# A change to a kernel

A Trainium2 kernel in Tile. Each change is traced through the code before it is run; then its result is given, and at the end why.

## The inputs

From the reference program:

~~~python
D_MODEL = 1024
BATCH = 1
SEQ = 256
DEPTH = 2
CHUNK = 64
N_MEM = 256
EPS = 1e-6
ROPE_BASE = 10000.0
MAX_POS_OFFSET = 16384
RET_HEADS = 4
RET_DK = 96
RET_DV = 96
RET_QK = RET_HEADS * RET_DK
RET_VW = RET_HEADS * RET_DV
HG_HEADS = 4
HG_DK = 128
HG_DV = 96
HG_QK = HG_HEADS * HG_DK
HG_VW = HG_HEADS * HG_DV
LRU_WIDTH = 256
LRU_BLOCKS = 4
LRU_BW = LRU_WIDTH // LRU_BLOCKS
CONV_W = 4
LRU_C = 8.0
D_IN = 2 * RET_QK + 2 * RET_VW + 2 * HG_QK + 2 * HG_VW + 2 * LRU_WIDTH
D_MIX = RET_VW + HG_VW + LRU_WIDTH
X_HEADS = 4
X_HD = D_MODEL // X_HEADS
D_FF = 2816
kernel_name = "hymba_ret_hgrn2_rglru_macaron_encoder"
F32 = jnp.float32
~~~

The reference program's inputs, by name, type and shape:

~~~text
x: float32 [1, 256, 1024]
mem: float32 [1, 256, 1024]
positions: int32 [1, 256]
ffn1_norm_g: float32 [2, 1024]
ffn1_w1: float32 [2, 1024, 2816]
ffn1_w3: float32 [2, 1024, 2816]
ffn1_w2: float32 [2, 2816, 1024]
mix_norm_g: float32 [2, 1024]
w_in: float32 [2, 1024, 3840]
ret_gn_g: float32 [2, 384]
hg_lb_param: float32 [2, 512]
hg_norm_g: float32 [2, 384]
lru_conv_w: float32 [2, 4, 256]
lru_conv_b: float32 [2, 256]
lru_wa: float32 [2, 4, 64, 64]
lru_ba: float32 [2, 256]
lru_wx: float32 [2, 4, 64, 64]
lru_bx: float32 [2, 256]
lru_lambda: float32 [2, 256]
w_out: float32 [2, 1024, 1024]
xattn_norm_g: float32 [2, 1024]
xattn_mem_g: float32 [2, 1024]
xattn_wq: float32 [2, 1024, 1024]
xattn_wkv: float32 [2, 1024, 2048]
xattn_wo: float32 [2, 1024, 1024]
ffn2_norm_g: float32 [2, 1024]
ffn2_w1: float32 [2, 1024, 2816]
ffn2_w3: float32 [2, 1024, 2816]
ffn2_w2: float32 [2, 2816, 1024]
final_norm_g: float32 [1024]
~~~

## The kernel

This version passes the check below. Parts that the changes do not touch are left out, as marked.

~~~python
from contextlib import ExitStack
import concourse.bass as bass
import concourse.tile as tile
from concourse import mybir
from concourse._compat import with_exitstack
F32 = mybir.dt.float32
F32R = mybir.dt.float32r
I32 = mybir.dt.int32
AF = mybir.ActivationFunctionType
ALU = mybir.AluOpType
AX = mybir.AxisListType
P = 128
D = 1024
S = 256
KD = D // P
FF = 2816
KF = FF // P
DEPTH = 2
EPS = 1e-6
NH = 4
CW = 256
SPLIT_AHEAD = 3
LOAD_AHEAD = 5
RAW_BUFS = 4
PART_BUFS = 3
E_BUFS = 1
QE_BUFS = 1
C_ID = 0
C_DEC = C_ID + 128
C_SMK = C_DEC + 4 * 256
C_BMK = C_SMK + 192
C_INV = C_BMK + 128
C_COLS = C_INV + 48
PI_LOW = 3.1415925
TWO_PI_PARTS = (6.28125, 0.00193023681640625, 5.066394805908203e-06, 3.968374073792802e-09)
TWO_PI = 6.283185307179586
GELU_C = 0.7978845608028654
SILU = "silu_and_others"
LNEXP = "natural_log_exp_and_others"
NO_SYNC = mybir.DependencyInfo(mybir.DependencyClass.NoSync, mybir.DependencyReason.DATA)
class Weights:
    def __init__(self, tc, pool, specs):
        self.tc, nc = tc, tc.nc
        self.nc, self.pool, self.specs = nc, pool, specs
        self.raw, self.parts = {}, {}
        self.n_load = self.n_split = self.n_take = 0
    def _load(self):
        i = self.n_load
        self.n_load += 1
        ap, k0, nk, c0, _ = self.specs[i]
        t = self.pool.tile([P, 4, CW], F32, name="w_raw", tag="w_raw", bufs=RAW_BUFS)
        self.nc.sync.dma_start(
            out=t[:, 0:nk, :],
            in_=ap[k0 * P:(k0 + nk) * P, c0:c0 + CW].rearrange("(k p) c -> p k c", p=P),
        )
        self.raw[i] = t
    def _split(self):
        nc, i = self.nc, self.n_split
        self.n_split += 1
        nk = self.specs[i][2]
        t = self.raw.pop(i)
        hi = self.pool.tile([P, 4, CW], F32R, name="w_hi", tag="w_hi", bufs=PART_BUFS)
        lo = self.pool.tile([P, 4, CW], F32R, name="w_lo", tag="w_lo", bufs=PART_BUFS)
        nc.scalar.copy(hi[:, 0:nk, :], t[:, 0:nk, :])
        nc.vector.tensor_tensor(
            out=lo[:, 0:nk, :], in0=t[:, 0:nk, :], in1=hi[:, 0:nk, :].bitcast(F32), op=ALU.subtract
        )
        self.parts[i] = (hi, lo)
    def take(self, key):
        i = self.n_take
        self.n_take += 1
        assert self.specs[i][4] == key, (self.specs[i], key)
        with self.tc.high_priority():
            while self.n_load < min(i + LOAD_AHEAD, len(self.specs)):
                self._load()
            while self.n_split < min(i + SPLIT_AHEAD, len(self.specs)):
                self._split()
        return self.parts.pop(i)
IN_COLS = [1536, 1792, 2048, 2304, 2560, 2816, 0, 256, 512, 3328, 3584, 768, 1024, 1280, 3072]
def weight_specs(a):
    out = []
    def gemm(key, w, nk, cs):
        for c in cs:
            for k0 in range(0, nk, 4):
                out.append((w, k0, min(4, nk - k0), c, key))
    for l in range(DEPTH):
        for f in ("ffn1", "ffn2"):
            if f == "ffn2":
                gemm("in", a["w_in"][l], KD, IN_COLS)
                gemm("kv", a["xattn_wkv"][l], KD, range(0, 2 * D, CW))
                gemm("out", a["w_out"][l], KD, range(0, D, CW))
                gemm("q", a["xattn_wq"][l], KD, range(0, D, CW))
                gemm("o", a["xattn_wo"][l], KD, range(0, D, CW))
            for c in range(0, FF, CW):
                gemm("w1", a[f + "_w1"][l], KD, [c])
                gemm("w3", a[f + "_w3"][l], KD, [c])
            gemm("w2", a[f + "_w2"][l], KF, range(0, D, CW))
    return out
@with_exitstack
def trunk(ctx: ExitStack, tc: tile.TileContext, a: dict, out: bass.AP, stop=None, dbg=None):
    nc = tc.nc
    PSUM = bass.MemoryType.PSUM
    const = ctx.enter_context(tc.tile_pool(name="const", bufs=1))
    keep = ctx.enter_context(tc.tile_pool(name="keep", bufs=1))
    wp = ctx.enter_context(tc.tile_pool(name="wp", bufs=1))
    small = ctx.enter_context(tc.tile_pool(name="small", bufs=2))
    ps = ctx.enter_context(tc.tile_pool(name="ps", bufs=4, space=PSUM))
    class Bank:
        def __init__(self, tag, split=None):
            t = ps.tile([P, 512], F32, name=tag, tag=tag, bufs=4)
            self.ap = t if split is None else t.rearrange("p (u s) -> p u s", u=split)
            self.first = None
        def __getitem__(self, i):
            return self.ap[i]
        def mm(self, acc, lhsT, rhs, begin, stop):
            if begin and self.first is not None:
                with tc.issue_after(self.first.ins):
                    nc.tensor.matmul(acc, lhsT, rhs, start=False, stop=stop, skip_group_check=True)
                return
            i = nc.tensor.matmul(acc, lhsT, rhs, start=begin, stop=stop, skip_group_check=True)
            if begin:
                self.first = i
        def mm3(self, acc, lhs, rhs, begin, stop):
            (lh, ll), (rh, rl) = lhs, rhs
            self.mm(acc, lh, rh, begin, False)
            self.mm(acc, lh, rl, False, False)
            self.mm(acc, ll, rh, False, stop)
    class Act:
        def __init__(self):
            self.table = self.load = None
            self.since = []
        def __call__(self, table, **kw):
            if table != self.table:
                self.load, self.table = nc.scalar.preload_act_table_set(table), table
                for i in self.since:
                    tc.add_manual_dep(self.load.ins, i.ins.name, NO_SYNC, reason="table")
                self.since = []
            with tc.issue_after(self.load.ins):
                self.since.append(nc.scalar.activation(**kw))
    act = Act()
    def mm_bank(split=None):
        return Bank("mm", split)
    def aux_bank():
        return ps.tile([P, 512], F32, name="aux", tag="aux", bufs=4)
    start = ctx.enter_context(ExitStack())
    sp = start.enter_context(tc.tile_pool(name="start", bufs=1))
    x_tok = sp.tile([P, 2, D], F32, name="x_tok")
    cst = const.tile([P, C_COLS], F32, name="cst")
    g_rows = sp.tile([KD, P], F32, name="g_rows")
    with tc.high_priority():
        for t in range(2):
            nc.sync.dma_start(out=x_tok[:, t, :], in_=a["x"][0, t * P:(t + 1) * P, :])
        nc.scalar.dma_start(out=cst[:, 0:P], in_=a["c_cst"][:, 0:P])
        nc.scalar.dma_start(out=g_rows, in_=a["ffn1_norm_g"][0].rearrange("(k p) -> k p", p=P))
    ident = cst[:, C_ID:C_ID + P]
    decay = cst[:, C_DEC:C_DEC + 4 * 256].rearrange("p (h c) -> p h c", h=4)
    smask = cst[:, C_SMK:C_SMK + 192].rearrange("p (l t) -> p l t", l=6)
    bmask = cst[:, C_BMK:C_BMK + 128].rearrange("p (b t) -> p b t", b=4)
    invf = cst[:, C_INV:C_INV + 48]
    ones = const.tile([P, P], F32, name="ones")
    nc.vector.memset(ones, 1.0)
    mean_col = const.tile([P, 1], F32, name="mean_col")
    nc.vector.memset(mean_col, 1.0 / D)
    mhalf = const.tile([P, 8], F32, name="mhalf")
    nc.vector.memset(mhalf, -0.5)
    rows = [("ffn1_norm_g", 8), ("mix_norm_g", 8), ("xattn_norm_g", 8), ("xattn_mem_g", 8), ("ffn2_norm_g", 8),
            ("ret_gn_g", 3), ("hg_norm_g", 3), ("hg_lb_param", 4), ("lru_conv_w", 8),
            ("lru_conv_b", 2), ("lru_ba", 2), ("lru_bx", 2), ("lru_lambda", 2)]
    vec_off, n = {}, 0
    for name, k in rows:
        vec_off[name] = (n, k)
        n += k
    NV = n
    vec = [const.tile([P, NV], F32, name=f"vec{l}") for l in range(DEPTH)]
    vec_rows = [small.tile([NV, P], F32, name=f"vec_rows{l}", bufs=1) for l in range(DEPTH)]
    for l in range(DEPTH):
        for name, k in rows:
            src = a[name][l]
            if name == "lru_conv_w":
                src = src.rearrange("w (k p) -> (w k) p", p=P)
            else:
                src = src.rearrange("(k p) -> k p", p=P)
            o = vec_off[name][0]
            nc.gpsimd.dma_start(out=vec_rows[l][o:o + k, :], in_=src)
    def turn_vectors():
        for l in range(DEPTH):
            tp = aux_bank()
            nc.tensor.transpose(tp[:, 0:NV], vec_rows[l][:, :], ident[0:NV, 0:NV])
            nc.vector.tensor_copy(vec[l], tp[:, 0:NV])
    def col(l, name, i=None):
        o, k = vec_off[name]
        return vec[l][:, o:o + k] if i is None else vec[l][:, o + i:o + i + 1]
    xT = keep.tile([P, KD, S], F32, name="xT")
    W = Weights(tc, wp, weight_specs(a))
    def rsqrt_col(dst, src, n, scale=None):
        if scale is None:
            nc.vector.tensor_scalar(out=dst, in0=src, scalar1=EPS, scalar2=None, op0=ALU.add)
        else:
            nc.vector.tensor_scalar(out=dst, in0=src, scalar1=scale, scalar2=EPS, op0=ALU.mult, op1=ALU.add)
        nc.gpsimd.tensor_tensor(out=dst, in0=dst, in1=mhalf[:, 0:n], op=ALU.pow)
    def split(hi, lo, src, scale=None):
        if scale is None:
            nc.scalar.copy(hi, src)
            nc.vector.tensor_tensor(out=lo, in0=src, in1=hi.bitcast(F32), op=ALU.subtract)
        else:
            nc.scalar.activation(out=hi, in_=src, func=AF.Copy, scale=scale)
            nc.vector.scalar_tensor_tensor(
                out=lo, in0=src, scalar=scale, in1=hi.bitcast(F32), op0=ALU.mult, op1=ALU.subtract)
    def gemm_w(key, nk, x, accs):
        xh, xl = x
        for k0 in range(0, nk, 4):
            wh, wl = W.take(key)
            for m, (bank, acc) in enumerate(accs):
                for k in range(min(4, nk - k0)):
                    sl = slice(m * P, (m + 1) * P)
                    bank.mm3(acc, (wh[:, k, sl], wl[:, k, sl]), (xh[:, k0 + k, :], xl[:, k0 + k, :]),
                             k0 + k == 0, k0 + k == nk - 1)
            yield
    def gemm_x(key, nk, x, bank, begin=True):
        xh, xl = x
        for k0 in range(0, nk, 4):
            wh, wl = W.take(key)
            for t in range(2):
                for k in range(min(4, nk - k0)):
                    sl = slice(t * P, (t + 1) * P)
                    bank.mm3(bank[:, t, :], (xh[:, k0 + k, sl], xl[:, k0 + k, sl]), (wh[:, k, :], wl[:, k, :]),
                             begin and k0 + k == 0, k0 + k == nk - 1)
            yield
    def run(g):
        for _ in g:
            pass
    class Norm:
        def __init__(self, l, name, gains=None):
            self.gains = col(l, name) if gains is None else gains
            self.hi = keep.tile([P, KD, S], F32R, name="xn_hi", tag="xn_hi", bufs=1)
            self.lo = keep.tile([P, KD, S], F32R, name="xn_lo", tag="xn_lo", bufs=1)
            self.ssq = small.tile([P, S], F32, name="ssq", tag="ssq", bufs=2)
        def parts(self, j, xj):
            split(self.hi[:, j, :], self.lo[:, j, :], xj, self.gains[:, j:j + 1])
        def square(self, j, xj):
            if j == 0:
                nc.scalar.square(self.ssq, xj)
            else:
                sq = small.tile([P, S], F32, name="sq", tag="sq", bufs=2)
                nc.scalar.square(sq, xj)
                nc.vector.tensor_tensor(out=self.ssq, in0=self.ssq, in1=sq, op=ALU.add)
        def finish(self):
            pc = aux_bank()
            for t in range(2):
                nc.tensor.matmul(pc[:, t:t + 1], self.ssq[:, t * P:(t + 1) * P], mean_col, start=True, stop=True)
            self.rc = small.tile([P, 2], F32, name="r_col", tag="r_col", bufs=2)
            rsqrt_col(self.rc, pc[:, 0:2], 2)
            dg = small.tile([P, 2, P], F32, name="r_diag", tag="r_diag", bufs=1)
            for t in range(2):
                nc.vector.tensor_scalar(out=dg[:, t, :], in0=ident, scalar1=self.rc[:, t:t + 1], scalar2=None,
                                        op0=ALU.mult)
            pr = aux_bank()
            nc.tensor.matmul(pr[:, 0:S], ones, dg.rearrange("p t c -> p (t c)"), start=True, stop=True)
            self.R = small.tile([P, S], F32, name="R", tag="R", bufs=2)
            nc.scalar.copy(self.R, pr[:, 0:S])
        @property
        def x(self):
            return self.hi, self.lo
    def residual(key, nk, x, scale, nxt):
        for c in range(0, KD, 2):
            banks = [mm_bank(2) for _ in range(2)]
            yield from gemm_w(key, nk, x, [(b, b[:, 0, :]) for b in banks])
            for m in range(2):
                j = c + m
                nc.vector.scalar_tensor_tensor(out=xT[:, j, :], in0=banks[m][:, 0, :], scalar=scale, in1=xT[:, j, :],
                                               op0=ALU.mult, op1=ALU.add)
                nxt.parts(j, xT[:, j, :])
                nxt.square(j, xT[:, j, :])
        nxt.finish()
    def ffn(l, f, nrm, nxt, last=False, setup=None):
        with tc.tile_pool(name="ffn", bufs=2) as fp:
            gh = fp.tile([P, KF, S], F32R, name="g_hi", bufs=1)
            gl = fp.tile([P, KF, S], F32R, name="g_lo", bufs=1)
            if setup is not None:
                setup = setup(fp)
            for c in range(0, KF, 2):
                uv = [mm_bank(2) for _ in range(2)]
                for u, key in enumerate(("w1", "w3")):
                    run(gemm_w(key, KD, nrm.x, [(b, b[:, u, :]) for b in uv]))
                for m in range(2):
                    t = fp.tile([P, 2, S], F32, name="f_t", bufs=2)
                    nc.vector.tensor_tensor(out=t, in0=uv[m].ap, in1=nrm.R[:, None, :].to_broadcast([P, 2, S]),
                                            op=ALU.mult)
                    s = fp.tile([P, S], F32, name="f_s", bufs=2)
                    act(SILU, out=s, in_=t[:, 0, :], func=AF.Silu)
                    nc.vector.tensor_tensor(out=s, in0=s, in1=t[:, 1, :], op=ALU.mult)
                    split(gh[:, c + m, :], gl[:, c + m, :], s)
                if setup is not None:
                    next(setup, None)
            if not last:
                run(residual("w2", KF, (gh, gl), 0.5, nxt))
            else:
                final((gh, gl), fp)
    def final(g, fp):
        fg = fp.tile([P, D], F32, name="fg", bufs=1)
        nc.gpsimd.dma_start(out=fg, in_=a["final_norm_g"][None, :].to_broadcast([P, D]))
        y = fp.tile([P, 2, D], F32, name="y", bufs=1)
        ss = fp.tile([P, 2, 4], F32, name="fss", bufs=1)
        i2 = fp.tile([P, P], F32, name="i2", bufs=1)
        nc.vector.tensor_scalar(out=i2, in0=ident, scalar1=2.0, scalar2=None, op0=ALU.mult)
        for c in range(4):
            bank = mm_bank(2)
# ... lines 308 to 312 left out
            for t in range(2):
                sq = small.tile([P, S], F32, name="sq", tag="sq", bufs=2)
# ... lines 315 to 317 left out
        rc = fp.tile([P, 2], F32, name="frc", bufs=1)
        nc.vector.tensor_reduce(out=rc, in_=ss, axis=AX.X, op=ALU.add)
        rsqrt_col(rc, rc, 2, scale=1.0 / D)
        for c in range(2):
            cs = slice(c * 512, (c + 1) * 512)
            nc.vector.tensor_scalar(out=y[:, 0, cs], in0=y[:, 0, cs], scalar1=rc[:, 0:1], scalar2=None, op0=ALU.mult)
            nc.sync.dma_start(out=out[0, 0:P, cs], in_=y[:, 0, cs])
            nc.scalar.activation(out=y[:, 1, cs], in_=y[:, 1, cs], func=AF.Copy, scale=rc[:, 1:2])
            nc.scalar.dma_start(out=out[0, P:S, cs], in_=y[:, 1, cs])
    def setup_angles(sp):
        pos_i = sp.tile([P, 2], I32, name="pos_i", bufs=1)
        nc.gpsimd.dma_start(out=pos_i, in_=a["positions"][0].rearrange("(t p) -> p t", p=P))
        nc.gpsimd.dma_start(out=cst[:, P:C_COLS], in_=a["c_cst"][:, P:C_COLS])
        pos = sp.tile([P, 2], F32, name="pos", bufs=1)
        nc.vector.tensor_copy(pos, pos_i)
        ang = sp.tile([P, 2, 48], F32, name="ang", bufs=1)
        for t in range(2):
            nc.vector.tensor_scalar(out=ang[:, t, :], in0=invf, scalar1=pos[:, t:t + 1], scalar2=None, op0=ALU.mult)
        kf = sp.tile([P, 2, 48], F32, name="kf", bufs=1)
        magic = 12582912.0
        nc.vector.tensor_scalar(out=kf, in0=ang, scalar1=1.0 / TWO_PI, scalar2=None, op0=ALU.mult)
        nc.vector.tensor_scalar(out=kf, in0=kf, scalar1=magic, scalar2=None, op0=ALU.add)
        nc.vector.tensor_scalar(out=kf, in0=kf, scalar1=magic, scalar2=None, op0=ALU.subtract)
        for part in TWO_PI_PARTS:
            nc.vector.scalar_tensor_tensor(out=ang, in0=kf, scalar=-part, in1=ang, op0=ALU.mult, op1=ALU.add)
        nc.vector.tensor_scalar(out=ang, in0=ang, scalar1=PI_LOW, scalar2=-PI_LOW, op0=ALU.min, op1=ALU.max)
        act(SILU, out=sin, in_=ang, func=AF.Sin)
        act(SILU, out=kf, in_=ang, func=AF.Sin, scale=0.5)
        nc.vector.tensor_tensor(out=kf, in0=kf, in1=kf, op=ALU.mult)
        nc.vector.tensor_scalar(out=cos, in0=kf, scalar1=-2.0, scalar2=1.0, op0=ALU.mult, op1=ALU.add)
    def setup_gates():
        def sm(shape, name):
            return small.tile(shape, F32, name=name, bufs=1)
# ... lines 351 to 361 left out
        for l in range(DEPTH):
            nc.vector.tensor_copy(lam[:, l, :], col(l, "lru_lambda"))
            nc.vector.tensor_scalar(out=ngb[:, l, :], in0=vec[l][:, vec_off["lru_ba"][0]:vec_off["lru_ba"][0] + 4],
                                    scalar1=-1.0, scalar2=None, op0=ALU.mult)
        nc.scalar.activation(out=q, in_=lam, func=AF.Abs)
        act(LNEXP, out=q, in_=q, func=AF.Exp, scale=-1.0)
        nc.vector.tensor_scalar(out=z, in0=q, scalar1=2.0, scalar2=None, op0=ALU.add)
        nc.vector.reciprocal(z, z)
# ... lines 370 to 380 left out
    def setup_mem(l, sp):
        m = sp.tile([P, 2, D], F32, name="m_tok", bufs=1)
        ms = sp.tile([P, 2], F32, name="m_ss", bufs=1)
        for t in range(2):
            nc.gpsimd.dma_start(out=m[:, t, :], in_=a["mem"][0, t * P:(t + 1) * P, :])
        yield
        yield
        for t in range(2):
            sq = sp.tile([P, D], F32, name="m_sq", bufs=1)
            nc.scalar.activation(out=sq, in_=m[:, t, :], func=AF.Square, accum_out=ms[:, t:t + 1])
        rsqrt_col(ms, ms, 2, scale=1.0 / D)
        for t in range(2):
            nc.vector.tensor_scalar(out=m[:, t, :], in0=m[:, t, :], scalar1=ms[:, t:t + 1], scalar2=None, op0=ALU.mult)
        yield
        for j in range(KD):
            tp = aux_bank()
            for t in range(2):
                nc.tensor.transpose(tp[:, t * P:(t + 1) * P], m[:, t, j * P:(j + 1) * P], ident)
            split(mem_h[:, j, :], mem_l[:, j, :], tp[:, 0:S], col(l, "xattn_mem_g", j))
            if j % 2:
                yield
    cos = const.tile([P, 2, 48], F32, name="cos")
    sin = const.tile([P, 2, 48], F32, name="sin")
    lb1 = const.tile([P, 4], F32, name="lb1")
    oml1 = const.tile([P, 4], F32, name="oml1")
    la = const.tile([P, 2, 2], F32, name="la")
    na = const.tile([P, 2, 2], F32, name="na")
    ngb = const.tile([P, 2, 4], F32, name="ngb")
    chunk0 = const.tile([P, S], F32, name="chunk0")
    nc.gpsimd.memset(chunk0, 1.0)
    nc.gpsimd.memset(chunk0[:, 0:S:64], 0.0)
    mem_h = keep.tile([P, KD, S], F32R, name="mem_h")
    mem_l = keep.tile([P, KD, S], F32R, name="mem_l")
    half64 = []
    for i in range(4):
        z = const.tile([P, 192], F32, name=f"half64_{i}")
        nc.gpsimd.memset(z, 0.0)
        half64.append(z)
    def mixer(l, nrm, nxt, kvp):
        with tc.tile_pool(name="mix", bufs=8) as mp:
            R, rc = nrm.R, nrm.rc
            mh = mp.tile([P, KD, S], F32R, name="mix_hi", bufs=1)
            ml = mp.tile([P, KD, S], F32R, name="mix_lo", bufs=1)
            def tokens_out(tok, j, gain):
                for i in range(3):
                    tp = aux_bank()
                    for t in range(2):
                        nc.tensor.transpose(tp[:, t * P:(t + 1) * P], tok[:, t, i * P:(i + 1) * P], ident)
                    split(mh[:, j + i, :], ml[:, j + i, :], tp[:, 0:S], col(l, gain, i))
            def w_pair(dst, j):
                bank = mm_bank(2)
                yield from gemm_w("in", KD, nrm.x, [(bank, bank[:, 0, :]), (bank, bank[:, 1, :])])
                with tc.high_priority():
                    nc.vector.tensor_tensor(out=dst[:, j:j + 2, :], in0=bank.ap,
                                            in1=R[:, None, :].to_broadcast([P, 2, S]), op=ALU.mult)
            def log_sigmoid(v, **kw):
                act(LNEXP, out=v, in_=kw.get("src", v), func=AF.Exp, scale=-1.0, bias=kw.get("bias", 0.0))
                act(LNEXP, out=v, in_=v, func=AF.Ln, bias=1.0)
            hf = mp.tile([P, 4, S], F32, name="hf", tag="t4")
            hk = mp.tile([P, 4, S], F32, name="hk", tag="t4")
            hq = mp.tile([P, 4, S], F32, name="hq", tag="t4")
# ... lines 442 to 459 left out
            rqk = [mp.tile([P, 768], F32, name="rqk", tag="t4") for _ in range(2)]
            rv = mp.tile([P, 2, 384], F32, name="rv", bufs=1)
            rg = mp.tile([P, 2, 384], F32, name="rg", bufs=1)
            hi = mp.tile([P, 2, 384], F32, name="hi", bufs=1)
            hg = mp.tile([P, 2, 384], F32, name="hg", bufs=1)
# ... lines 465 to 467 left out
            def x_cols(c):
                acc = mm_bank(2)
                run(gemm_x("in", KD, nrm.x, acc))
                with tc.high_priority():
                    for dst, d0, s0, n in dest[c]:
                        for t in range(2):
                            o = dst[t][:, d0:d0 + n] if dst is rqk else dst[:, t, d0:d0 + n]
                            nc.scalar.activation(out=o, in_=acc[:, t, s0:s0 + n], func=AF.Copy, scale=rc[:, t:t + 1])
            O_h = mp.tile([P, 2, 384], F32, name="oh", tag="t4")
            hg_E, hg_q = {}, {}
            def hgrn_decay(h):
                G = mp.tile([P, S], F32, name="G", tag="t1", bufs=2)
                nc.vector.tensor_tensor_scan(out=G, data0=chunk0, data1=hf[:, h, :], initial=0.0,
                                             op0=ALU.mult, op1=ALU.subtract if neg else ALU.add)
                E = mp.tile([P, 8, S], F32, name="E", tag="E", bufs=E_BUFS)
# ... lines 483 to 511 left out
                qe = mp.tile([P, 6, S], F32, name="qe", tag="qe", bufs=QE_BUFS)
# ... lines 513 to 516 left out
            def hgrn(h, t):
# ... lines 518 to 533 left out
                m = mp.tile([P, 6, 32], F32, name="hm", tag="hm", bufs=2)
                nc.vector.tensor_tensor(out=m, in0=sb, in1=smask, op=ALU.mult)
                r = mp.tile([P, 32], F32, name="hr", tag="hr", bufs=2)
                nc.vector.tensor_reduce(out=r, in_=m.rearrange("p l t -> p t l"), axis=AX.X, op=ALU.add)
                s = mp.tile([P, P], F32, name="hs", tag="hs", bufs=3)
# ... lines 539 to 543 left out
                if t:
                    po.mm(po[:, 0, :], E[:, 7, 0:P], E[:, 7, P:S], True, True)
                    sx = mp.tile([P, P], F32, name="hs", tag="hs", bufs=3)
# ... lines 547 to 551 left out
            def head_norm(o, gate, center):
                for t in range(2):
                    o4 = o[:, t, :].rearrange("p (h e) -> p h e", h=4)
                    st = small.tile([P, 4], F32, name="st", tag="st", bufs=4)
# ... lines 556 to 560 left out
                    sq = mp.tile([P, 2, S], F32, name="sq", tag="t2", bufs=3)
                    sq = sq.rearrange("p a b -> p (a b)")[:, 0:384]
                    nc.scalar.square(sq, o[:, t, :])
                    st = small.tile([P, 4], F32, name="st", tag="st", bufs=4)
# ... lines 565 to 569 left out
            lru = [mp.tile([P, 4, S], F32, name="lru", tag="t4") for _ in range(3)]
# ... lines 571 to 589 left out
            def tanh_and_silu():
                for j in range(2):
                    act(SILU, out=gt[:, j, :], in_=gr[:, j, :], func=AF.Tanh, scale=na[:, l, j:j + 1])
                u = mp.tile([P, 2, S], F32, name="gelu", tag="t2", bufs=3)
                nc.scalar.square(u, lg)
                nc.vector.tensor_scalar(out=u, in0=u, scalar1=GELU_C * 0.044715, scalar2=GELU_C, op0=ALU.mult, op1=ALU.add)
                nc.vector.tensor_tensor(out=u, in0=u, in1=lg, op=ALU.mult)
                act(SILU, out=u, in_=u, func=AF.Tanh)
                nc.vector.scalar_tensor_tensor(out=lg, in0=u, scalar=1.0, in1=lg, op0=ALU.add, op1=ALU.mult)
                for g in (hg, rg):
                    act(SILU, out=g, in_=g, func=AF.Silu)
# ... lines 601 to 613 left out
            qT = mp.tile([96, 4, S], F32, name="qT", tag="t4")
            kT = mp.tile([96, 4, S], F32, name="kT", tag="t4")
            def rope():
                for t in range(2):
# ... lines 618 to 621 left out
                    ro = mp.tile([P, 768], F32, name="ro", tag="t4")
                    r8 = ro.rearrange("p (h e) -> p h e", h=8)
                    tm = [mp.tile([P, 8, 48], F32, name="tm", tag="t2", bufs=3) for _ in range(2)]
# ... lines 625 to 636 left out
            def hgrn_head(h):
                hgrn(h, 0)
                hgrn(h, 1)
            O_r = mp.tile([P, 2, 384], F32, name="or", tag="t4")
            def ret(h):
# ... lines 642 to 644 left out
                s = mp.tile([P, 384], F32, name="rs", tag="rs", bufs=2)
# ... lines 646 to 655 left out
            k_mem = kvp.tile([P, KD, S], F32, name="k_mem")
            v_mem = kvp.tile([P, 2, D], F32, name="v_mem")
            def keys(c):
                bank = mm_bank(2)
                run(gemm_w("kv", KD, (mem_h, mem_l), [(bank, bank[:, 0, :]), (bank, bank[:, 1, :])]))
                with tc.high_priority():
                    nc.scalar.copy(k_mem[:, c:c + 2, :], bank.ap)
            def values(c):
                bank = mm_bank(2)
                run(gemm_x("kv", KD, (mem_h, mem_l), bank))
                with tc.high_priority():
                    nc.scalar.copy(v_mem[:, :, c * CW:(c + 1) * CW], bank.ap)
# ... lines 668 to 703 left out
    def attention(l, nrm, nxt, k_mem, v_mem):
        with tc.tile_pool(name="att", bufs=1) as ap:
            oh = ap.tile([P, KD, S], F32R, name="o_hi")
            ol = ap.tile([P, KD, S], F32R, name="o_lo")
            r16 = small.tile([P, 2], F32, name="r16", tag="r16", bufs=2)
            nc.vector.tensor_scalar(out=r16, in0=nrm.rc, scalar1=1.0 / 16, scalar2=None, op0=ALU.mult)
            for h in range(NH):
                bank = mm_bank(2)
                run(gemm_w("q", KD, nrm.x, [(bank, bank[:, 0, :]), (bank, bank[:, 1, :])]))
                qh = ap.tile([P, 2, S], F32R, name="q_hi", bufs=2)
                ql = ap.tile([P, 2, S], F32R, name="q_lo", bufs=2)
                split(qh, ql, bank.ap)
                kh = ap.tile([P, 2, S], F32R, name="k_hi", bufs=2)
                kl = ap.tile([P, 2, S], F32R, name="k_lo", bufs=2)
                split(kh, kl, k_mem[:, 2 * h:2 * h + 2, :])
                vh = ap.tile([P, 2, S], F32R, name="v_hi", bufs=2)
                vl = ap.tile([P, 2, S], F32R, name="v_lo", bufs=2)
# ... lines 721 to 727 left out
                nb = small.tile([P, 2], F32, name="nb", tag="nb", bufs=2)
                nc.vector.tensor_reduce(out=nb, in_=sc.ap, axis=AX.X, op=ALU.max, negate=True)
                nc.vector.tensor_tensor(out=nb, in0=nb, in1=r16, op=ALU.mult)
                p = ap.tile([P, 2, S], F32, name="p", bufs=2)
                sm = small.tile([P, 2], F32, name="sm", tag="sm", bufs=2)
# ... lines 733 to 743 left out
                ph = ap.tile([P, 2, S], F32R, name="p_hi", bufs=2)
                pl = ap.tile([P, 2, S], F32R, name="p_lo", bufs=2)
                split(ph, pl, tp)
                po = Bank("aux", 2)
                for e in range(2):
                    es = slice(e * P, (e + 1) * P)
                    for m in range(2):
                        po.mm3(po[:, e, :], (vh[:, m, es], vl[:, m, es]), (ph[:, m, :], pl[:, m, :]), m == 0, m == 1)
                split(oh[:, 2 * h:2 * h + 2, :], ol[:, 2 * h:2 * h + 2, :], po.ap)
            run(residual("o", KD, (oh, ol), 1.0, nxt))
    tp = aux_bank()
    nc.tensor.transpose(tp[:, 0:KD], g_rows, ident[0:KD, 0:KD])
    g0 = const.tile([P, KD], F32, name="g0")
    nc.vector.tensor_copy(g0, tp[:, 0:KD])
    nrm = Norm(0, "ffn1_norm_g", g0)
    xb = [Bank("aux", 2) for _ in range(4)]
    for t in range(2):
        for j in range(KD):
            nc.tensor.transpose(xb[j // 2][:, j % 2, t * P:(t + 1) * P], x_tok[:, t, j * P:(j + 1) * P], ident)
    for j in range(KD):
        nrm.parts(j, xb[j // 2][:, j % 2, :])
    for j in range(0, KD, 2):
        nc.vector.tensor_copy(xT[:, j:j + 2, :], xb[j // 2].ap)
        nrm.square(j, xT[:, j, :])
        nrm.square(j + 1, xT[:, j + 1, :])
    nrm.finish()
    def dump():
        nc.sync.dma_start(out=out[0].rearrange("(p j) s -> p j s", p=P), in_=xT.rearrange("p (a b) s -> p a (b s)", b=4))
    start.close()
    gates_w = []
    def setup(l):
        def steps(sp):
            gw = keep.tile([P, 2, 2, P], F32, name="gw", tag="gw", bufs=1)
            gates_w.append(gw)
            yield
            yield
            if l == 0:
                setup_angles(sp)
            yield
            nc.gpsimd.memset(gw, 0.0)
            for i, w in enumerate(("lru_wa", "lru_wx")):
                for q in range(2):
                    qs = slice(64 * q, 64 * q + 64)
                    nc.gpsimd.dma_start(out=gw[qs, i, :, qs], in_=a[w][l].rearrange("(b q) c d -> q c b d", q=2)[q])
            if l == 0:
                yield
                turn_vectors()
            yield from setup_mem(l, sp)
        return steps
    for l in range(DEPTH):
        nxt = Norm(l, "mix_norm_g")
        if stop != "mix":
            ffn(l, "ffn1", nrm, nxt, setup=setup(l))
            nrm = nxt
        if stop == "ffn":
            return dump()
        with tc.tile_pool(name="kvp", bufs=1) as kvp:
            nxt = Norm(l, "xattn_norm_g")
            k = mixer(l, nrm, nxt, kvp)
            if stop == "mix":
                return dump()
            nrm = nxt
            nxt = Norm(l, "ffn2_norm_g")
            attention(l, nrm, nxt, *k)
            if stop == "att":
                return dump()
            nrm = nxt
        last = l == DEPTH - 1
        nxt = None if last else Norm(l + 1, "ffn1_norm_g")
        ffn(l, "ffn2", nrm, nxt, last)
        nrm = nxt
_INS = ["x", "mem", "positions", "ffn1_norm_g", "ffn1_w1", "ffn1_w3", "ffn1_w2", "mix_norm_g", "w_in",
        "ret_gn_g", "hg_lb_param", "hg_norm_g", "lru_conv_w", "lru_conv_b", "lru_wa", "lru_ba", "lru_wx",
        "lru_bx", "lru_lambda", "w_out", "xattn_norm_g", "xattn_mem_g", "xattn_wq", "xattn_wkv", "xattn_wo",
        "ffn2_norm_g", "ffn2_w1", "ffn2_w3", "ffn2_w2", "final_norm_g"]
_OUTS = [((1, S, D), "float32")]
_INV_FREQ = [
# ... lines 821 to 826 left out
    0.000215443477, 0.00017782794, 0.000146779916, 0.000121152756]
def _constants():
    import numpy as np
    cst = np.zeros((P, C_COLS), np.float32)
    cst[:, C_ID:C_ID + P] = np.eye(P)
    p = np.arange(P)
    dec = np.zeros((P, 4, 256))
    for h in range(4):
        lg = np.log1p(-2.0 ** (-5.0 - h))
        for b, (j0, t0) in enumerate(((0, 0), (0, 128))):
            j, t = (j0 + p)[:, None], (t0 + p)[None, :]
            same = j // 64 == t // 64
            dist = np.where(same, np.abs(t - j), t - j)
            ok = same | (j // 64 < t // 64)
            dec[:, h, b * 128:(b + 1) * 128] = np.where(ok, np.exp(lg * np.where(ok, dist, 0)), 0.0) * 96 ** -0.5
    cst[:, C_DEC:C_DEC + 4 * 256] = dec.reshape(P, -1)
    jj, tt = (p % 32)[:, None], np.arange(32)[None, :]
    smk = np.zeros((P, 6, 32))
    for i, b in enumerate((16, 8, 4, 2, 1)):
        smk[:, i] = (jj // (2 * b) == tt // (2 * b)) & (jj // b != tt // b)
    smk[:, 5] = jj == tt
    cst[:, C_SMK:C_SMK + 192] = smk.reshape(P, -1)
    cst[:, C_BMK:C_BMK + 128] = (p[:, None] // 32 == np.arange(P)[None, :] // 32)
    cst[:, C_INV:C_INV + 48] = np.array(_INV_FREQ, np.float32)[None, :]
    return cst
def kernel(**inputs):
    import numpy as _np
    import concourse.bacc as _bacc
    import concourse.tile as _tile
    from concourse import mybir as _mybir
    from concourse.bass_utils import run_bass_kernel_spmd as _run
    nc = _bacc.Bacc("TRN2", target_bir_lowering=False, num_devices=1)
    src = {name: _np.ascontiguousarray(inputs[name]) for name in _INS}
    src["c_cst"] = _constants()
    arrays, args = {}, {}
    for name, arr in src.items():
        arrays[f"in_{name}_dram"] = arr
        args[name] = nc.dram_tensor(f"in_{name}_dram", arr.shape, _mybir.dt.from_np(arr.dtype),
                                    kind="ExternalInput").ap()
    shape, dtype = _OUTS[0]
    o = nc.dram_tensor("out_0_dram", shape, _mybir.dt.from_np(_np.dtype(dtype)), kind="ExternalOutput").ap()
    with _tile.TileContext(nc) as tc:
        trunk(tc, args, o)
    r = _run(nc, [arrays], core_ids=[0])
    return r.results[0]["out_0_dram"]
~~~

## The check

Each version is built for the chip and then run in the instruction-level simulator with its race detector on. The run must end, and the outputs must be finite and agree with the reference within bounds. A version can fail by a data race, a semaphore race, a deadlock, NaN or inf, wrong values, a read of memory that it has not written, or a refusal by the build. The simulator fills memory that was never written with NaN and refuses most reads of bytes that still belong to an earlier tile. Tile gives a tile its slot at its first write; tiles of one tag take their slots in the order in which the code first writes them, while other ready work may be reordered; a deadlock over slots is found when the kernel is built.

## Change 1, to the kernel above

~~~diff
--- before.py
+++ after.py
@@ -1,3 +1,4 @@
+from collections import namedtuple
 from contextlib import ExitStack
 import concourse.bass as bass
 import concourse.tile as tile
@@ -39,25 +40,24 @@
 LNEXP = "natural_log_exp_and_others"
 NO_SYNC = mybir.DependencyInfo(mybir.DependencyClass.NoSync, mybir.DependencyReason.DATA)
 class Weights:
-    def __init__(self, tc, pool, specs):
-        self.tc, nc = tc, tc.nc
-        self.nc, self.pool, self.specs = nc, pool, specs
+    def __init__(self, tc, pool, flat, pieces):
+        self.tc, self.nc, self.pool = tc, tc.nc, pool
+        self.flat, self.pieces = flat, pieces
         self.raw, self.parts = {}, {}
-        self.n_load = self.n_split = self.n_take = 0
+        self.n_load = self.n_split = self.n_take = self.off = 0
     def _load(self):
         i = self.n_load
         self.n_load += 1
-        ap, k0, nk, c0, _ = self.specs[i]
-        t = self.pool.tile([P, 4, CW], F32, name="w_raw", tag="w_raw", bufs=RAW_BUFS)
+        n = self.pieces[i].nk * CW
+        t = self.pool.tile([P, 4 * CW], F32, name="w_raw", tag="w_raw", bufs=RAW_BUFS)
         self.nc.sync.dma_start(
-            out=t[:, 0:nk, :],
-            in_=ap[k0 * P:(k0 + nk) * P, c0:c0 + CW].rearrange("(k p) c -> p k c", p=P),
-        )
-        self.raw[i] = t
+            out=t[:, 0:n], in_=self.flat[self.off:self.off + P * n].rearrange("(p c) -> p c", p=P))
+        self.off += P * n
+        self.raw[i] = t.rearrange("p (k c) -> p k c", k=4)
     def _split(self):
         nc, i = self.nc, self.n_split
         self.n_split += 1
-        nk = self.specs[i][2]
+        nk = self.pieces[i].nk
         t = self.raw.pop(i)
         hi = self.pool.tile([P, 4, CW], F32R, name="w_hi", tag="w_hi", bufs=PART_BUFS)
         lo = self.pool.tile([P, 4, CW], F32R, name="w_lo", tag="w_lo", bufs=PART_BUFS)
@@ -69,33 +69,38 @@
     def take(self, key):
         i = self.n_take
         self.n_take += 1
-        assert self.specs[i][4] == key, (self.specs[i], key)
+        assert self.pieces[i].key == key, (self.pieces[i], key)
         with self.tc.high_priority():
-            while self.n_load < min(i + LOAD_AHEAD, len(self.specs)):
+            while self.n_load < min(i + LOAD_AHEAD, len(self.pieces)):
                 self._load()
-            while self.n_split < min(i + SPLIT_AHEAD, len(self.specs)):
+            while self.n_split < min(i + SPLIT_AHEAD, len(self.pieces)):
                 self._split()
         return self.parts.pop(i)
 IN_COLS = [1536, 1792, 2048, 2304, 2560, 2816, 0, 256, 512, 3328, 3584, 768, 1024, 1280, 3072]
-def weight_specs(a):
+Piece = namedtuple("Piece", "key name l k0 nk c0")
+def weight_pieces():
     out = []
-    def gemm(key, w, nk, cs):
+    def gemm(key, name, l, nk, cs):
         for c in cs:
             for k0 in range(0, nk, 4):
-                out.append((w, k0, min(4, nk - k0), c, key))
+                out.append(Piece(key, name, l, k0, min(4, nk - k0), c))
     for l in range(DEPTH):
         for f in ("ffn1", "ffn2"):
             if f == "ffn2":
-                gemm("in", a["w_in"][l], KD, IN_COLS)
-                gemm("kv", a["xattn_wkv"][l], KD, range(0, 2 * D, CW))
-                gemm("out", a["w_out"][l], KD, range(0, D, CW))
-                gemm("q", a["xattn_wq"][l], KD, range(0, D, CW))
-                gemm("o", a["xattn_wo"][l], KD, range(0, D, CW))
+                gemm("in", "w_in", l, KD, IN_COLS)
+                gemm("kv", "xattn_wkv", l, KD, range(0, 2 * D, CW))
+                gemm("out", "w_out", l, KD, range(0, D, CW))
+                gemm("q", "xattn_wq", l, KD, range(0, D, CW))
+                gemm("o", "xattn_wo", l, KD, range(0, D, CW))
             for c in range(0, FF, CW):
-                gemm("w1", a[f + "_w1"][l], KD, [c])
-                gemm("w3", a[f + "_w3"][l], KD, [c])
-            gemm("w2", a[f + "_w2"][l], KF, range(0, D, CW))
+                gemm("w1", f + "_w1", l, KD, [c])
+                gemm("w3", f + "_w3", l, KD, [c])
+            gemm("w2", f + "_w2", l, KF, range(0, D, CW))
     return out
+VECTORS = [("ffn1_norm_g", 8), ("mix_norm_g", 8), ("xattn_norm_g", 8), ("xattn_mem_g", 8), ("ffn2_norm_g", 8),
+           ("ret_gn_g", 3), ("hg_norm_g", 3), ("hg_lb_param", 4), ("lru_conv_w", 8),
+           ("lru_conv_b", 2), ("lru_ba", 2), ("lru_bx", 2), ("lru_lambda", 2)]
+NV = sum(k for _, k in VECTORS)
 @with_exitstack
 def trunk(ctx: ExitStack, tc: tile.TileContext, a: dict, out: bass.AP, stop=None, dbg=None):
     nc = tc.nc
@@ -142,16 +147,14 @@
         return Bank("mm", split)
     def aux_bank():
         return ps.tile([P, 512], F32, name="aux", tag="aux", bufs=4)
-    start = ctx.enter_context(ExitStack())
-    sp = start.enter_context(tc.tile_pool(name="start", bufs=1))
-    x_tok = sp.tile([P, 2, D], F32, name="x_tok")
+    xT = keep.tile([P, KD, S], F32, name="xT")
     cst = const.tile([P, C_COLS], F32, name="cst")
-    g_rows = sp.tile([KD, P], F32, name="g_rows")
+    vec = const.tile([P, DEPTH, NV], F32, name="vec")
     with tc.high_priority():
-        for t in range(2):
-            nc.sync.dma_start(out=x_tok[:, t, :], in_=a["x"][0, t * P:(t + 1) * P, :])
+        for j in (0, 4):
+            nc.sync.dma_start(out=xT[:, j:j + 4, :], in_=a["x_t"][:, j:j + 4, :])
+        nc.scalar.dma_start(out=vec, in_=a["vectors"])
         nc.scalar.dma_start(out=cst[:, 0:P], in_=a["c_cst"][:, 0:P])
-        nc.scalar.dma_start(out=g_rows, in_=a["ffn1_norm_g"][0].rearrange("(k p) -> k p", p=P))
     ident = cst[:, C_ID:C_ID + P]
     decay = cst[:, C_DEC:C_DEC + 4 * 256].rearrange("p (h c) -> p h c", h=4)
     smask = cst[:, C_SMK:C_SMK + 192].rearrange("p (l t) -> p l t", l=6)
@@ -163,35 +166,14 @@
     nc.vector.memset(mean_col, 1.0 / D)
     mhalf = const.tile([P, 8], F32, name="mhalf")
     nc.vector.memset(mhalf, -0.5)
-    rows = [("ffn1_norm_g", 8), ("mix_norm_g", 8), ("xattn_norm_g", 8), ("xattn_mem_g", 8), ("ffn2_norm_g", 8),
-            ("ret_gn_g", 3), ("hg_norm_g", 3), ("hg_lb_param", 4), ("lru_conv_w", 8),
-            ("lru_conv_b", 2), ("lru_ba", 2), ("lru_bx", 2), ("lru_lambda", 2)]
     vec_off, n = {}, 0
-    for name, k in rows:
+    for name, k in VECTORS:
         vec_off[name] = (n, k)
         n += k
-    NV = n
-    vec = [const.tile([P, NV], F32, name=f"vec{l}") for l in range(DEPTH)]
-    vec_rows = [small.tile([NV, P], F32, name=f"vec_rows{l}", bufs=1) for l in range(DEPTH)]
-    for l in range(DEPTH):
-        for name, k in rows:
-            src = a[name][l]
-            if name == "lru_conv_w":
-                src = src.rearrange("w (k p) -> (w k) p", p=P)
-            else:
-                src = src.rearrange("(k p) -> k p", p=P)
-            o = vec_off[name][0]
-            nc.gpsimd.dma_start(out=vec_rows[l][o:o + k, :], in_=src)
-    def turn_vectors():
-        for l in range(DEPTH):
-            tp = aux_bank()
-            nc.tensor.transpose(tp[:, 0:NV], vec_rows[l][:, :], ident[0:NV, 0:NV])
-            nc.vector.tensor_copy(vec[l], tp[:, 0:NV])
     def col(l, name, i=None):
         o, k = vec_off[name]
-        return vec[l][:, o:o + k] if i is None else vec[l][:, o + i:o + i + 1]
-    xT = keep.tile([P, KD, S], F32, name="xT")
-    W = Weights(tc, wp, weight_specs(a))
+        return vec[:, l, o:o + k] if i is None else vec[:, l, o + i:o + i + 1]
+    W = Weights(tc, wp, a["weights"], weight_pieces())
     def rsqrt_col(dst, src, n, scale=None):
         if scale is None:
             nc.vector.tensor_scalar(out=dst, in0=src, scalar1=EPS, scalar2=None, op0=ALU.add)
@@ -230,10 +212,11 @@
         for _ in g:
             pass
     class Norm:
-        def __init__(self, l, name, gains=None):
-            self.gains = col(l, name) if gains is None else gains
-            self.hi = keep.tile([P, KD, S], F32R, name="xn_hi", tag="xn_hi", bufs=1)
-            self.lo = keep.tile([P, KD, S], F32R, name="xn_lo", tag="xn_lo", bufs=1)
+        def __init__(self, l, name, mem=False):
+            self.gains = col(l, name)
+            if not mem:
+                self.hi = keep.tile([P, KD, S], F32R, name="xn_hi", tag="xn_hi", bufs=1)
+                self.lo = keep.tile([P, KD, S], F32R, name="xn_lo", tag="xn_lo", bufs=1)
             self.ssq = small.tile([P, S], F32, name="ssq", tag="ssq", bufs=2)
         def parts(self, j, xj):
             split(self.hi[:, j, :], self.lo[:, j, :], xj, self.gains[:, j:j + 1])
@@ -244,7 +227,7 @@
                 sq = small.tile([P, S], F32, name="sq", tag="sq", bufs=2)
                 nc.scalar.square(sq, xj)
                 nc.vector.tensor_tensor(out=self.ssq, in0=self.ssq, in1=sq, op=ALU.add)
-        def finish(self):
+        def finish(self, R=None):
             pc = aux_bank()
             for t in range(2):
                 nc.tensor.matmul(pc[:, t:t + 1], self.ssq[:, t * P:(t + 1) * P], mean_col, start=True, stop=True)
@@ -256,7 +239,7 @@
                                         op0=ALU.mult)
             pr = aux_bank()
             nc.tensor.matmul(pr[:, 0:S], ones, dg.rearrange("p t c -> p (t c)"), start=True, stop=True)
-            self.R = small.tile([P, S], F32, name="R", tag="R", bufs=2)
+            self.R = small.tile([P, S], F32, name="R", tag="R", bufs=2) if R is None else R
             nc.scalar.copy(self.R, pr[:, 0:S])
         @property
         def x(self):
@@ -292,6 +275,7 @@
                     split(gh[:, c + m, :], gl[:, c + m, :], s)
                 if setup is not None:
                     next(setup, None)
+            run(setup or ())
             if not last:
                 run(residual("w2", KF, (gh, gl), 0.5, nxt))
             else:
@@ -326,7 +310,7 @@
             nc.scalar.dma_start(out=out[0, P:S, cs], in_=y[:, 1, cs])
     def setup_angles(sp):
         pos_i = sp.tile([P, 2], I32, name="pos_i", bufs=1)
-        nc.gpsimd.dma_start(out=pos_i, in_=a["positions"][0].rearrange("(t p) -> p t", p=P))
+        nc.gpsimd.dma_start(out=pos_i, in_=a["pos"])
         nc.gpsimd.dma_start(out=cst[:, P:C_COLS], in_=a["c_cst"][:, P:C_COLS])
         pos = sp.tile([P, 2], F32, name="pos", bufs=1)
         nc.vector.tensor_copy(pos, pos_i)
@@ -361,7 +345,7 @@
         lam, q, z, h = (sm([P, 2, 2], "sp_" + n) for n in "lqzh")
         for l in range(DEPTH):
             nc.vector.tensor_copy(lam[:, l, :], col(l, "lru_lambda"))
-            nc.vector.tensor_scalar(out=ngb[:, l, :], in0=vec[l][:, vec_off["lru_ba"][0]:vec_off["lru_ba"][0] + 4],
+            nc.vector.tensor_scalar(out=ngb[:, l, :], in0=vec[:, l, vec_off["lru_ba"][0]:vec_off["lru_ba"][0] + 4],
                                     scalar1=-1.0, scalar2=None, op0=ALU.mult)
         nc.scalar.activation(out=q, in_=lam, func=AF.Abs)
         act(LNEXP, out=q, in_=q, func=AF.Exp, scale=-1.0)
@@ -379,24 +363,20 @@
         nc.vector.tensor_scalar(out=la, in0=lam, scalar1=-8.0, scalar2=None, op0=ALU.mult)
         nc.vector.tensor_scalar(out=na, in0=lam, scalar1=8.0, scalar2=None, op0=ALU.mult)
     def setup_mem(l, sp):
-        m = sp.tile([P, 2, D], F32, name="m_tok", bufs=1)
-        ms = sp.tile([P, 2], F32, name="m_ss", bufs=1)
-        for t in range(2):
-            nc.gpsimd.dma_start(out=m[:, t, :], in_=a["mem"][0, t * P:(t + 1) * P, :])
+        m = sp.tile([P, KD, S], F32, name="m_t", bufs=1)
+        nc.gpsimd.dma_start(out=m, in_=a["mem_t"])
         yield
-        yield
-        for t in range(2):
-            sq = sp.tile([P, D], F32, name="m_sq", bufs=1)
-            nc.scalar.activation(out=sq, in_=m[:, t, :], func=AF.Square, accum_out=ms[:, t:t + 1])
-        rsqrt_col(ms, ms, 2, scale=1.0 / D)
-        for t in range(2):
-            nc.vector.tensor_scalar(out=m[:, t, :], in0=m[:, t, :], scalar1=ms[:, t:t + 1], scalar2=None, op0=ALU.mult)
-        yield
+        if l == 0:
+            n = Norm(l, "xattn_mem_g", mem=True)
+            for j in range(KD):
+                n.square(j, m[:, j, :])
+                if j % 4 == 3:
+                    yield
+            n.finish(R_mem)
+            yield
         for j in range(KD):
-            tp = aux_bank()
-            for t in range(2):
-                nc.tensor.transpose(tp[:, t * P:(t + 1) * P], m[:, t, j * P:(j + 1) * P], ident)
-            split(mem_h[:, j, :], mem_l[:, j, :], tp[:, 0:S], col(l, "xattn_mem_g", j))
+            nc.vector.tensor_tensor(out=m[:, j, :], in0=m[:, j, :], in1=R_mem, op=ALU.mult)
+            split(mem_h[:, j, :], mem_l[:, j, :], m[:, j, :], col(l, "xattn_mem_g", j))
             if j % 2:
                 yield
     cos = const.tile([P, 2, 48], F32, name="cos")
@@ -409,6 +389,7 @@
     chunk0 = const.tile([P, S], F32, name="chunk0")
     nc.gpsimd.memset(chunk0, 1.0)
     nc.gpsimd.memset(chunk0[:, 0:S:64], 0.0)
+    R_mem = const.tile([P, S], F32, name="R_mem")
     mem_h = keep.tile([P, KD, S], F32R, name="mem_h")
     mem_l = keep.tile([P, KD, S], F32R, name="mem_l")
     half64 = []
@@ -751,43 +732,25 @@
                         po.mm3(po[:, e, :], (vh[:, m, es], vl[:, m, es]), (ph[:, m, :], pl[:, m, :]), m == 0, m == 1)
                 split(oh[:, 2 * h:2 * h + 2, :], ol[:, 2 * h:2 * h + 2, :], po.ap)
             run(residual("o", KD, (oh, ol), 1.0, nxt))
-    tp = aux_bank()
-    nc.tensor.transpose(tp[:, 0:KD], g_rows, ident[0:KD, 0:KD])
-    g0 = const.tile([P, KD], F32, name="g0")
-    nc.vector.tensor_copy(g0, tp[:, 0:KD])
-    nrm = Norm(0, "ffn1_norm_g", g0)
-    xb = [Bank("aux", 2) for _ in range(4)]
-    for t in range(2):
-        for j in range(KD):
-            nc.tensor.transpose(xb[j // 2][:, j % 2, t * P:(t + 1) * P], x_tok[:, t, j * P:(j + 1) * P], ident)
+    nrm = Norm(0, "ffn1_norm_g")
     for j in range(KD):
-        nrm.parts(j, xb[j // 2][:, j % 2, :])
-    for j in range(0, KD, 2):
-        nc.vector.tensor_copy(xT[:, j:j + 2, :], xb[j // 2].ap)
+        nrm.parts(j, xT[:, j, :])
+    for j in range(KD):
         nrm.square(j, xT[:, j, :])
-        nrm.square(j + 1, xT[:, j + 1, :])
     nrm.finish()
     def dump():
         nc.sync.dma_start(out=out[0].rearrange("(p j) s -> p j s", p=P), in_=xT.rearrange("p (a b) s -> p a (b s)", b=4))
-    start.close()
     gates_w = []
     def setup(l):
         def steps(sp):
             gw = keep.tile([P, 2, 2, P], F32, name="gw", tag="gw", bufs=1)
             gates_w.append(gw)
             yield
-            yield
             if l == 0:
                 setup_angles(sp)
             yield
-            nc.gpsimd.memset(gw, 0.0)
-            for i, w in enumerate(("lru_wa", "lru_wx")):
-                for q in range(2):
-                    qs = slice(64 * q, 64 * q + 64)
-                    nc.gpsimd.dma_start(out=gw[qs, i, :, qs], in_=a[w][l].rearrange("(b q) c d -> q c b d", q=2)[q])
-            if l == 0:
-                yield
-                turn_vectors()
+            nc.gpsimd.dma_start(out=gw, in_=a["gates_w"][l])
+            yield
             yield from setup_mem(l, sp)
         return steps
     for l in range(DEPTH):
@@ -812,10 +775,6 @@
         nxt = None if last else Norm(l + 1, "ffn1_norm_g")
         ffn(l, "ffn2", nrm, nxt, last)
         nrm = nxt
-_INS = ["x", "mem", "positions", "ffn1_norm_g", "ffn1_w1", "ffn1_w3", "ffn1_w2", "mix_norm_g", "w_in",
-        "ret_gn_g", "hg_lb_param", "hg_norm_g", "lru_conv_w", "lru_conv_b", "lru_wa", "lru_ba", "lru_wx",
-        "lru_bx", "lru_lambda", "w_out", "xattn_norm_g", "xattn_mem_g", "xattn_wq", "xattn_wkv", "xattn_wo",
-        "ffn2_norm_g", "ffn2_w1", "ffn2_w3", "ffn2_w2", "final_norm_g"]
 _OUTS = [((1, S, D), "float32")]
 _INV_FREQ = [
     1.0, 0.825404167, 0.681292057, 0.562341332, 0.464158893, 0.383118689, 0.316227764, 0.261015743, 0.215443477,
@@ -849,6 +808,29 @@
     cst[:, C_BMK:C_BMK + 128] = (p[:, None] // 32 == np.arange(P)[None, :] // 32)
     cst[:, C_INV:C_INV + 48] = np.array(_INV_FREQ, np.float32)[None, :]
     return cst
+def _pack(inputs):
+    import numpy as np
+    v = {name: np.asarray(arr) for name, arr in inputs.items()}
+    def feature_major(arr):
+        return np.ascontiguousarray(arr[0].T.reshape(KD, P, S).transpose(1, 0, 2))
+    out = {"x_t": feature_major(v["x"]), "mem_t": feature_major(v["mem"])}
+    out["pos"] = np.ascontiguousarray(v["positions"].reshape(2, P).T)
+    out["final_norm_g"] = np.ascontiguousarray(v["final_norm_g"])
+    rows = [v[name].reshape(DEPTH, k, P) for name, k in VECTORS]
+    out["vectors"] = np.ascontiguousarray(np.concatenate(rows, axis=1).transpose(2, 0, 1))
+    gates = np.zeros((DEPTH, 2, 64, 2, 2, 2, 64), np.float32)
+    for i, name in enumerate(("lru_wa", "lru_wx")):
+        w = v[name].reshape(DEPTH, 2, 2, 64, 64)
+        for q in range(2):
+            gates[:, q, :, i, :, q, :] = w[:, :, q].transpose(0, 2, 1, 3)
+    out["gates_w"] = gates.reshape(DEPTH, P, 2, 2, P)
+    flat = []
+    for p in weight_pieces():
+        w = v[p.name][p.l, p.k0 * P:(p.k0 + p.nk) * P, p.c0:p.c0 + CW]
+        flat.append(w.reshape(p.nk, P, CW).transpose(1, 0, 2).reshape(-1))
+    out["weights"] = np.concatenate(flat)
+    out["c_cst"] = _constants()
+    return out
 def kernel(**inputs):
     import numpy as _np
     import concourse.bacc as _bacc
@@ -856,8 +838,7 @@
     from concourse import mybir as _mybir
     from concourse.bass_utils import run_bass_kernel_spmd as _run
     nc = _bacc.Bacc("TRN2", target_bir_lowering=False, num_devices=1)
-    src = {name: _np.ascontiguousarray(inputs[name]) for name in _INS}
-    src["c_cst"] = _constants()
+    src = _pack(inputs)
     arrays, args = {}, {}
     for name, arr in src.items():
         arrays[f"in_{name}_dram"] = arr
~~~

### Trace

**Step 1. The diff, in order.**
- `Weights`: takes `flat, pieces`. `_load` makes `w_raw` `[P, 4*CW]` (4096 bytes, as before), reads `P*n` flat elements, and stores a `(k c)` view.
- `weight_pieces` returns `Piece` tuples. `VECTORS` and `NV` move to module level.
- Start pool, `x_tok` and `g_rows` go. `xT` is loaded by two sync DMAs and `vec` `[P, DEPTH, NV]` by one scalar DMA.
- `vec_rows` and `turn_vectors` go. `col` indexes `vec[:, l, ...]`.
- `Norm` gains `mem=`, and `finish` gains `R=`.
- `ffn` gets `run(setup or ())`.
- `setup_angles` reads `a["pos"]`. `setup_gates` reads `vec[:, l, ...]`.
- `setup_mem` uses feature-major `m_t`, plus a new const tile `R_mem`.
- The opening transposes go, and `gw` is loaded by one DMA.
- `_pack` replaces `_INS` on the host.

**Step 2. Do the weight offsets and layout agree?** The host emits `w.reshape(p.nk, P, CW).transpose(1, 0, 2).reshape(-1)`, so within a piece the order is p, k, c.

The device reads `flat[off:off+P*n]` as `(p c)` with `n = nk*CW`. Element (p, k*256+c) is therefore row k*128+p of the piece, which matches the old `"(k p) c -> p k c"`.
- Piece 0: `nk=4`, n=1024, off 0 to 131072. Piece 1: off 131072 to 262144.
- A w2 tail: k0=20, nk=2, n=512, so 65536 elements. The host emits 2·128·256 = 65536.

Both sides call `weight_pieces()`, and loads advance by one piece each, so `off` stays in step to the last. On a tail only columns 0:512 are written, and `_split` reads `t[:, 0:nk, :]` with nk=2, which is the same bytes. Layout agrees.

**Step 3. Piece fields and order.** `Piece(key, name, l, k0, min(4, nk - k0), c0)` follows `"key name l k0 nk c0"`. The gemm calls keep their order, so the `take` assertion sees the keys it saw before. `v[p.name][p.l, rows, cols]` equals the former `a[...][l]` slice.

**Step 4. Vector columns.** `v[name].reshape(DEPTH, k, P)` is joined on axis 1 and transposed (2,0,1), giving [128, 2, 66]: 40+3+3+4+8+2+2+2+2 = 66.

For `lru_conv_w` (4 rows of 256), index w*2+k matches the removed `"w (k p) -> (w k) p"`. `lru_ba` and `lru_bx` stay adjacent, so the four-column `ngb` read keeps its meaning.

Who writes `vec` before the first read, `nrm.parts` with `gains[:, j:j+1]`? `nc.scalar.dma_start(out=vec, in_=a["vectors"])` is traced earlier, and Tile tracks that dependency. Left-out lines of `setup_gates` and `mixer` could index `vec[l]`; they are not visible and cannot be judged.

**Step 5. Is `xT` right from DMA?** `arr[0].T.reshape(KD, P, S).transpose(1, 0, 2)` puts feature j*128+p, token s at [p, j, s]. This is what transposing `x_tok[:, t, j*P:(j+1)*P]` into column block t produced.

Trips j=0 and j=4 cover j 0..3 and 4..7, so all eight blocks are written. `split` now takes SBUF for `src`. ScalarE and VectorE both read SBUF, and all operands start at partition 0, so the Trainium skill's quadrant condition for two SBUF inputs does not arise. Legal operands.

**Step 6. Does the setup generator finish before the mixer?** `range(0, 22, 2)` gives 11 `next` calls. Layer 0 yields:
- 1 after `gw` is created;
- 2 after the angles;
- 3 after the `gw` DMA;
- 4 after the `m` DMA;
- 5 and 6 after squares j=3 and j=7;
- 7 after `finish(R_mem)`;
- 8 to 11 after splits j=1, 3, 5, 7.

The eleventh call reaches the last split, and `run(setup or ())` exhausts the rest. Layer 1 has 3+1+4 = 8 yields. In ffn2, setup is None and `run(())` does nothing. All of `mem_h` and `mem_l` is written before `keys(c)` is traced.

**Step 7. Is the memory norm right?** `square(0)` writes `ssq`; j=1..7 add into it. The matmul with `mean_col` = 1/1024 gives the mean, and `rsqrt_col` adds EPS and raises to -0.5, as the removed scale=1/D route did.

`ones` times the diagonal places r(token) on every partition, and `nc.scalar.copy` writes it to `R_mem`. Then `m[:, j, :]` times `R_mem` and times the gain is the old product. Squares read `m` before its in-place scaling in trace order. Layer 1 skips the norm but reloads raw `m_t`. `R_mem` depends only on `mem`, is const, and was written in layer 0. Values stand.

**Step 8. Can the extra Norm block a slot?** First writes of `ssq` (bufs=2) run: opening norm, memory norm, then `nxt` inside `residual`. The third needs one of these two released, and the opening `ssq` will do. Its last readers are the `pc` matmuls of the opening `finish`, which wait for nothing later.

`r_col` has the same order, and the opening `rc` is last read when building `dg`. In layer 0 the single `r_diag` slot passes on after the `pr` matmul. `R` is untouched because `finish(R_mem)` bypasses the tag. The skipped `xn_hi`/`xn_lo` matter: allocating those bufs=1 tiles there would collide with ffn1's live input, but `if not mem` prevents it. `finish` never names `hi`.

`aux` gets two short-lived banks, `pc` and `pr`, each released by its reader. No cycle.

**Step 9. PSUM flags.** `pc[:, 0:1]` and `pc[:, 1:2]` both use `start=True` in one bank. The Trainium skill on PSUM says such a start clears the bits and not the data. Each column is one complete group, so column 0 survives.

**Step 10. Gate blocks.** `gates[:, q, :, i, :, q, :]` uses plain integers and slices, giving (DEPTH, c, b, d). The right side, `w[:, :, q].transpose(0, 2, 1, 3)`, is (DEPTH, c, b, d).

After the reshape, partition 64q+c, column 64q+d, matrix i, pair b holds block 2b+q, as the old DMAs did. Off-diagonal quarters are zero from `np.zeros`, replacing the memset. One DMA writes every byte. Layer 1's `gw` takes its slot after layer 0's reads, tracked by Tile.

**Step 11. Remaining names and space.** `a["pos"]` is `reshape(2, P).T`, so [p, t] is position t*128+p. `final_norm_g` is packed, and `c_cst` remains.

Persistent space: `R_mem` adds 1024 bytes; two `vec_rows` of 512 bytes and `g0` leave. The ffn pool loses `m_sq` and `m_ss`; `m_t` is 8192 bytes like `m_tok`. No growth. The largest flat tensor is about 52.6 million floats, some 210 MB, under the HBM size the Trainium skill gives.

**Step 12. Forecast.** No fault was found. The riskiest new access is layer 1's read of `R_mem`, written only under `if l == 0`; `n.finish(R_mem)`, which the seventh of the 11 `next` calls in layer 0 reaches, closes it. What remains is risk in left-out lines that might still index `vec` the old way. The version should pass.

Verdict before the run: it passes the check (chance of passing: 88 in 100).

### Result

The version passed the check.

## Why change 1 passed

A near version read memory that it had not written, or went out of bounds:

~~~text
RuntimeError: Attempt to read data for sbuf tensor mem_h_94 (id: 21) accessed memory that's uninitialized
~~~

From that version to this one:

~~~diff
--- before.py
+++ after.py
@@ -276,4 +276,5 @@
                 if setup is not None:
                     next(setup, None)
+            run(setup or ())
             if not last:
                 run(residual("w2", KF, (gh, gl), 0.5, nxt))
@@ -746,5 +747,4 @@
             gates_w.append(gw)
             yield
-            yield
             if l == 0:
                 setup_angles(sp)
~~~

The easiest place to break was the memory setup generator, which `ffn` advances once per trip of `for c in range(0, KF, 2)`: 22 feature blocks give 11 `next(setup, None)` calls. The passing layer 0 has 3 yields in `steps` and 8 in `setup_mem` (1 after the `m` load, 2 in the squares, 1 after `n.finish(R_mem)`, 4 in the splits). The eleventh call therefore runs splits j=6 and j=7 and stops at the last yield.

The near version had one more bare `yield` and no `run(setup or ())`. Its twelve yields leave the eleventh call at the yield after j=5. Blocks 6 and 7 of `mem_h` and `mem_l` are never traced in layer 0, yet `keys(c)` and `values(c)` multiply all KD blocks. The message names `mem_h_94` as uninitialized; that the reader is one of these matmuls is likely, since it names no instruction.

By the count, either edit alone would suffice: without the extra yield the loop already reaches j=7, and with the drain any remainder is traced (neither alone was run). The rule is Python generator semantics in the code, plus the checker's refusal of unwritten reads in the message.

On a chip. No chip run of this version is shown, and a pass in the simulator leaves that open.

The trace in hindsight. The forecast was right. Step 6 decided it: 11 calls, 11 yields, and the drain behind them, the point the near version's message confirms. One step has a wrong number: step 11, "about 52.6 million floats". Per layer the pieces hold 3,932,160 + 2,097,152 + 3,145,728 + 17,301,504 = 26,476,544, so two layers hold 52,953,088, about 212 MB; its conclusion stands. Step 8 also errs in saying that allocating `xn_hi` and `xn_lo` for the memory norm would collide with ffn1's live input: a tile takes its slot at its first write, the memory norm never writes these tiles, and `nxt = Norm(l, "mix_norm_g")` already makes tiles of the same tags before `ffn` runs, so `if not mem` is not what prevents a collision. Step 4 left open whether unseen lines in `setup_gates` or `mixer` still index `vec` the old way; the pass settles that no such use breaks the result in the simulator.

To carry over. When setup work is a generator advanced once per loop trip, recount its yields against the trips after adding or removing a stage, and look for a drain before the first consumer of its last writes.
